# A change to a kernel

A Trainium2 kernel in Tile. Each change is traced through the code before it is run; then its result is given, and at the end why.

## The inputs

From the reference program:

~~~python
D_MODEL = 1024
BATCH = 1
SEQ = 1024
DEPTH = 1
HEAD_DIM = 64
NA_HEADS = 8
NA_WIDTH = NA_HEADS * HEAD_DIM
NA_KH = 8
NA_KW = 16
GRID_W = 64
SWA_Q_HEADS = 8
SWA_KV_HEADS = 2
SWA_WIDTH = SWA_Q_HEADS * HEAD_DIM
SWA_KV_WIDTH = SWA_KV_HEADS * HEAD_DIM
SWA_WINDOW = 128
SWA_BLOCK = 128
ROPE_THETA = 10000.0
MIX_WIDTH = NA_WIDTH + SWA_WIDTH
LN_EPS = 1e-5
MASK_VALUE = -1e30
SECTION_WIDTHS = (NA_WIDTH, NA_WIDTH, NA_WIDTH, NA_WIDTH, SWA_WIDTH, SWA_KV_WIDTH, SWA_KV_WIDTH, SWA_WIDTH)
IN_WIDTH = sum(SECTION_WIDTHS)
SPLIT_POINTS = tuple(sum(SECTION_WIDTHS[:i + 1]) for i in range(len(SECTION_WIDTHS) - 1))
DEEPNORM_ALPHA = (2.0 * DEPTH) ** 0.25
DEEPNORM_BETA = (8.0 * DEPTH) ** -0.25
kernel_name = "hymba_natten_swa_deepnorm_encoder"
_drawn_inputs = setup_inputs
def setup_inputs(seed: int = 0) -> dict:
    key = jax.random.key(seed)
    k_x, k_in, k_rpb, k_sink, k_out, k_g, k_b = jax.random.split(key, 7)
    x = jax.random.normal(k_x, (BATCH, SEQ, D_MODEL), jnp.float32)
    col_scale = jnp.concatenate([
        jnp.ones((2 * NA_WIDTH,), jnp.float32),
        jnp.full((NA_WIDTH,), DEEPNORM_BETA, jnp.float32),
        jnp.ones((NA_WIDTH + SWA_WIDTH + SWA_KV_WIDTH,), jnp.float32),
        jnp.full((SWA_KV_WIDTH,), DEEPNORM_BETA, jnp.float32),
        jnp.ones((SWA_WIDTH,), jnp.float32),
    ])
    w_in = jax.random.normal(k_in, (DEPTH, D_MODEL, IN_WIDTH), jnp.float32) * (D_MODEL ** -0.5) * col_scale
    rel_pos_bias = 0.02 * jax.random.normal(k_rpb, (DEPTH, NA_HEADS, 2 * NA_KH - 1, 2 * NA_KW - 1), jnp.float32)
    sink_logits = 0.5 * jax.random.normal(k_sink, (DEPTH, SWA_Q_HEADS), jnp.float32)
    w_out = jax.random.normal(k_out, (DEPTH, MIX_WIDTH, D_MODEL), jnp.float32) * (MIX_WIDTH ** -0.5) * DEEPNORM_BETA
    ln_gain = 1.0 + 0.02 * jax.random.normal(k_g, (DEPTH, D_MODEL), jnp.float32)
    ln_bias = 0.02 * jax.random.normal(k_b, (DEPTH, D_MODEL), jnp.float32)
    return {"x": x, "w_in": w_in, "rel_pos_bias": rel_pos_bias, "sink_logits": sink_logits,
            "w_out": w_out, "ln_gain": ln_gain, "ln_bias": ln_bias}
def setup_inputs(seed=0):
    import zlib
    import numpy as np
    out = dict(_drawn_inputs(seed))
    spreads = {}
    factors = {'rel_pos_bias': 64.0, 'sink_logits': 64.0, 'ln_gain': 7.316, 'ln_bias': 7.415}
    for name, (base, spread) in spreads.items():
        noise = np.random.default_rng([zlib.crc32(name.encode()), seed]).standard_normal(out[name].shape)
        drawn = base * np.exp(spread * noise) if base else spread * noise
        out[name] = __import__('jax').numpy.asarray(drawn.astype(out[name].dtype))
    for name, factor in factors.items():
        out[name] = (out[name] * factor).astype(out[name].dtype)
    return out
~~~

## The kernel

This version passes the check below. Parts that the changes do not touch are left out, as marked.

~~~python
from contextlib import ExitStack
import concourse.bass as bass
import concourse.tile as tile
from concourse import mybir
from concourse.masks import make_identity
F32 = mybir.dt.float32
F32R = mybir.dt.float32r
F16 = mybir.dt.float16
I32 = mybir.dt.int32
BF16 = mybir.dt.bfloat16
AF = mybir.ActivationFunctionType
ALU = mybir.AluOpType
S = 1024
D = 1024
HD = 64
GW = 64
ROWS = 16
KT = D // 128
ALPHA = 2.0 ** 0.25
EPS = 1e-5
NEG = -1e30
PSCALE = 2.0 ** 14
MSCALE = 2.0 ** -44
QSCALE = 2.0 ** -15
LTT, LPP, BP, BH, BR, ND, NA, NX, F1 = 1, 6, 2, 9, 5, 1, 1, 6, 0.2
NSPLIT, NP = 6, 2
ORDER = ["zb0", "z0", "zb1", "kb", "qb0", "z1", "qb1", "zb2", "qb2", "k0", "qb3", "zb3", "q0", "k1", "q1",
         "k2", "q2", "z2", "k3", "q3", "z3"]
NPRO = 6
NS = 21 - NPRO
NR = 8
FILL = ORDER[NPRO:]
FILL_AT = [0, 8, 17, 25, 33, 41, 49, 57, 66, 74, 81, 89, 97, 105, 112, 121, 123.5, 126, 128, 131, 136]
ZTAG = {"z3": "zv", "zb3": "zc", "z2": "zs", "zb1": "zd", "zb2": "ze"}
KO = (2, 3, 4, 5, 6, 7, 0, 1)
X1_AT = ((0,), (1,), (2,), (3, 4), (5,), (6, 7), (), ())
Z3_END = 119
WIN_AT = [186, 202, 218, 234]
VA_AT = [46, 49, 52, 55]
VA_STEP = [(0, 1, 1), (0, 1, 3), (1, 0, 1), (1, 0, 3)]
WO_TAG = ("wor", "wor", "raw", "raw") + ("wr",) * 5 + ("wor", "wor", "raw", "raw", "raw", "wr", "wr")
WO_SCAN = ((9, 2), (12, 4), (10, 6), (13, 8), (14, 10), (15, 13))
WO_PREV = {15: ("s", 9), 0: ("s", 10), 1: ("s", 15), 2: ("s", 12), 3: ("s", 13), 11: ("s", 14)}
WO_SCALE = 55
M_AT = [105, 112, 118, 120]
WO_AT = [67, 71, 75, 79, 84, 88, 93, 98]
WO_LD = [16, 22, 19, 25, 36, 39, 42, 45, 48, 112, 116, 28, 130, 130, 130, 130]
WP = 256
WIN0 = (0, 8, 24, 40)
WINW = (24, 32, 32, 24)
NROW = (11, 12)
NKEY = tuple(12 * w for w in WINW)
BOFF = (0, 23 * WINW[0], 23 * WINW[0], 23 * (WINW[0] + WINW[1]))
BTOT = 23 * (WINW[0] + WINW[1] + WINW[3])
ROPE_PERM = list(range(0, 16)) + list(range(32, 48)) + list(range(16, 32)) + list(range(48, 64))
SWAP = list(range(16, 32)) + list(range(0, 16))
def hybrid_block(ctx, tc, xT, x, wt, wv, wo, bias, sink, gain, lbias, cos, sin, bmask, out):
    nc = tc.nc
    PS = bass.MemoryType.PSUM
    const = ctx.enter_context(tc.tile_pool(name="const", bufs=1))
    big = ctx.enter_context(tc.tile_pool(name="big", bufs=8))
    wp = ctx.enter_context(tc.tile_pool(name="wp", bufs=3))
    zp = ctx.enter_context(tc.tile_pool(name="zp", bufs=1))
    dram = ctx.enter_context(tc.tile_pool(name="dram", bufs=1, space=bass.MemoryType.DRAM))
    ps2 = ctx.enter_context(tc.tile_pool(name="ps2", bufs=2, space=PS))
    ps1 = ctx.enter_context(tc.tile_pool(name="ps1", bufs=1, space=PS))
    def bank(tag):
        bufs = {"pj": 2, "s": 4, "t": 2}[tag]
        return (ps1 if bufs == 1 else ps2).tile([128, 512], F32, tag=tag, name=f"ps_{tag}", bufs=bufs)
    vd = dram.tile([4, S, 256], F16, name="vd")
    vwin = [dram.tile([4, ROWS, WINW[b] * 256], F16, name=f"vwin{b}") for b in range(4)]
    taken = [0]
    def big_tile(name, shape=(128, 2, 512), dt=F32R):
        n = taken[0]
        taken[0] += 1
        tag = "big" if n < 8 or 16 <= n < 24 or n >= 32 + NS else "big2"
        return big.tile(list(shape), dt, tag=tag, name=name)
    xh, xl, x16h, x16l = {}, {}, {}, {}
    for half in range(2):
        for k in range(KT):
            t = big_tile(f"x{half}{k}", dt=F32 if half else F32R)
            xh[half, k], xl[half, k] = t[:, 0, :], t[:, 1, :]
    zt = {}
    def zslot(name, tag="z"):
        return zp.tile([128, S], F32, tag=tag, name=name, bufs=3 if tag == "z" else 1)
    identf = const.tile([128, 128], F32, name="identf")
    make_identity(nc, identf)
    vb = zp.tile([128, 8, 2, 2, HD], F16, tag="zv", name="vb", bufs=1)
    vsc = const.tile([128, 1], F32, name="vsc")
    vrs = const.tile([128, 1], F32, name="vrs")
    zc = const.tile([128, 3], F32, name="zc")
    zi = const.tile([128, 2], F32, name="zi")
    mc = const.tile([128, 1], F32, name="mc")
    wom = const.tile([128, 16], F32, name="wom")
    wog = const.tile([128, 1], F32, name="wog")
    wos = const.tile([128, 1], F32, name="wos")
    yc = const.tile([128, 1], F32, name="yc")
    invt = const.tile([128, 2], F32, name="invt")
    NT = len(ORDER)
    unit = const.tile([128, 2], F32, name="unit")
    runit = const.tile([128, 2], F32, name="runit")
    xrs, xsc, wvs = unit[:, 0:1], runit[:, 0:1], runit[:, 1:2]
    vdq = const.tile([128, 1], F32, name="vdq")
    NW = NPRO + 1
    wm = const.tile([128, 2 * NPRO + NS], F32, name="wm")
    wg = const.tile([128, NW], F32, name="wg")
    wsc = const.tile([128, NW], F32, name="wsc")
    inv = const.tile([128, NW], F32, name="inv")
    sg = const.tile([128, 3], F32, name="sg")
    rsg = const.tile([128, 1], F32, name="rsg")
    junk = zp.tile([128, 2048], BF16, tag="ze", name="junk", bufs=1)
    warm = const.tile([128, 128], F16, name="warm")
    nc.vector.memset(warm, 0.0)
    ones = const.tile([128, 128], BF16, name="ones")
    nc.vector.memset(ones, 2.0 ** -13)
    bm = const.tile([128, 384], F32, name="bm")
    sk = const.tile([128, 8], F32, name="sk")
    nsk = const.tile([128, 8], F32, name="nsk")
    raws, parts, tiles = {}, {}, {}
    def stk(kind):
        if kind == "q":
            return tiles["kq"].tile([128, S], F16, tag="qs", name="qs", bufs=4)
        return tiles["kq"].tile([128, S], F16, tag="ks", name="ks", bufs=8)
    ENG = ("act", "dve", "pool", "sp")
    queues = {e: [] for e in ENG}
    clock = {"step": None}
    class Op:
        def __init__(self, eng, fn, deps, prio):
            self.eng, self.fn, self.deps, self.step = eng, fn, [d for d in deps if d is not None], None
            self.prio, self.born, self.lag = prio, clock["step"], 2 if eng == "sp" else 0
        def emit(self):
            self.fn()
            self.step = -1 if clock["step"] is None else clock["step"]
    def enq(eng, fn, *deps, prio=1, after=0):
        op = Op(eng, fn, deps, prio)
        if clock["step"] is not None:
            queues[eng].append(op)
        elif after:
            events.setdefault(ran[0] + after, []).append(op.emit)
        else:
            op.emit()
        return op
    ran, events = [0], {}
    def pop(eng, n, top=1, same=False):
        q = queues[eng]
        ready = [op for op in q if op.prio <= top and all(
            d.step is not None and d.step + d.lag < clock["step"] + (same and op.prio == 0 and d.eng == "act") for d in op.deps)]
        for op in sorted(ready, key=lambda op: op.prio)[:n]:
            q.remove(op)
            op.emit()
    def need(*ops):
        for op in ops:
            if op.step is None:
                need(*op.deps)
                queues[op.eng].remove(op)
                op.emit()
    NH = 2 * len(ORDER)
    NL = NH - 2 * NR
    def w_load(m):
        if m < NL:
            raw = wp.tile([128, 4, 128], F32, tag="wr", name=f"wr{m}", bufs=5)
            nc.sync.dma_start(raw, wt[m // 2, m % 2])
            raws[m] = raw
    def w_split(m):
        if m >= NH:
            return
        def hi():
            h = wp.tile([128, 4, 128], F16, tag="wh", name=f"wh{m}", bufs=4)
            l = wp.tile([128, 4, 128], F16, tag="wl", name=f"wl{m}", bufs=4)
            parts[m] = (h, l)
            nc.scalar.activation(h, raws[m], AF.Copy, scale=scale)
        def lo():
            h, l = parts[m]
            raw = raws.pop(m)
            nc.gpsimd.tensor_scalar(raw, raw, scale, 1.0, op0=ALU.mult, op1=ALU.mult)
            nc.gpsimd.tensor_sub(l, raw, h)
        g = min(m // 2, NPRO)
        scale = wsc[:, g:g + 1]
# ... lines 179 to 184 left out
    def w_scan(m):
        nc.scalar.activation(junk[:, :512], raws[m].rearrange("p k c -> p (k c)"), AF.Abs, accum_out=wm[:, m:m + 1])
# ... lines 187 to 189 left out
        ps = bank("t")
# ... lines 191 to 212 left out
    def own(kind, p, j):
        if (kind, p, j) not in stks:
            stks[kind, p, j] = stk(kind)
        return stks[kind, p, j]
    def split_hl(h, l, src, scaled, eng):
        def hi():
            if scaled:
                nc.scalar.activation(h(), src, AF.Copy, scale=QSCALE)
            else:
                nc.scalar.copy(h(), src)
        def lo():
            if scaled:
                nc.vector.scalar_tensor_tensor(l(), src, QSCALE, h(), op0=ALU.mult, op1=ALU.subtract)
            else:
                (nc.gpsimd if eng == "pool" else nc.vector).tensor_sub(l(), src, h())
        return hi, lo
    def split_q(p, half, src, dep=None):
        sl = slice(512 * half, 512 * half + 512)
        ops = []
# ... lines 232 to 240 left out
        return ops
    def split_k(p, half, src, dep=None):
        sl = slice(512 * half, 512 * half + 512)
        ops = []
# ... lines 245 to 250 left out
            def dup_(w, j=j, a=a, o=o):
                t = own(w, p, j)
                nc.gpsimd.tensor_copy(t[o, sl], t[a, sl])
# ... lines 254 to 260 left out
    def rope(ps, half):
        live = clock["step"] is not None
        sl = slice(512 * half, 512 * half + 512)
        eng, mul = ("pool", nc.gpsimd) if live else ("dve", nc.vector)
        raw = tiles["ap"].tile([128, 512], F32, tag="va", name="rp_raw", bufs=6)
        sw = tiles["ap"].tile([128, 512], F32, tag="va", name="rp_sw", bufs=6)
        o1 = enq("act", lambda: nc.scalar.activation(raw, ps, AF.Copy, scale=QSCALE), prio=0)
        o2 = enq("dve", lambda: nc.vector.stream_shuffle(sw, raw, SWAP), o1, after=2)
        o3 = enq(eng, lambda: mul.tensor_mul(raw, raw, tiles["cos"][:, sl]), o2, after=3)
        o4 = enq(eng, lambda: mul.tensor_mul(sw, sw, tiles["sin"][:, sl]), o2, after=3)
        o5 = enq(eng, lambda: mul.tensor_add(raw, raw, sw), o3, o4, after=4)
        return raw, o1, o5
# ... lines 273 to 300 left out
    def z_col(e):
        i = 0 if e in (4, 0, 5) else 1 if e == 1 else 2
        return zc[:, i:i + 1]
    groups = []
    def new_group():
        if len(groups) >= 2:
            need(*groups[-2])
        return bank("pj")
# ... lines 309 to 336 left out
    def run_to(c):
        while ran[0] < c:
            pump(1)
            ran[0] += 1
            for fn in events.pop(ran[0], ()):
                fn()
    def pump(n):
        while n > 0 and fill:
            try:
                next(fill[0])
                n -= 1
            except StopIteration:
                fill.pop(0)
    ordered = ExitStack()
    with ExitStack() as vctx:
        vp = vctx.enter_context(tc.tile_pool(name="vp", bufs=2))
        vw = vctx.enter_context(tc.tile_pool(name="vw", bufs=1))
        wvh, wvl = [], []
        wvm = vw.tile([128, KT], F32, name="wvm")
        ps = bank("t")
        for _ in range(26):
            nc.tensor.matmul(ps[:, :128], warm, warm, start=True, stop=True)
        wraw, xraw, nst = {}, {}, [0]
        def wv_stage(k):
            nst[0] += 1
            return vp.tile([128, 640], F32, tag=("wvr", "vt")[(nst[0] - 1) // 3 % 2], name="wvraw", bufs=3)
        def load_x(half, k, cuts=(0, 512)):
            raw = xraw[k] = vp.tile([128, 512], F32, tag="xr", name="xraw", bufs=4)
            for a, b in zip(cuts, cuts[1:]):
                nc.sync.dma_start(raw[:, a:b], xT[half, k, :, a:b])
                yield
            for a, b in zip(cuts, cuts[1:]):
                (nc.scalar.copy if len(cuts) == 2 else nc.vector.tensor_copy)(xh[half, k][:, a:b], raw[:, a:b])
                yield
            for a, b in zip(cuts, cuts[1:]):
                nc.vector.tensor_sub(xl[half, k][:, a:b], raw[:, a:b], xh[half, k][:, a:b].bitcast(F32))
                yield
        def load_wv(k, cuts=(0, 640)):
            raw = wraw[k] = wv_stage(k)
            for a, b in zip(cuts, cuts[1:]):
                nc.sync.dma_start(raw[:, a:b], wv[k, :, a:b])
                yield
            h = vw.tile([128, 640], F32R, name=f"wvh{k}")
            l = vw.tile([128, 640], F32R, name=f"wvl{k}")
            wvh.append(h)
            wvl.append(l)
            for a, b in zip(cuts, cuts[1:]):
                nc.scalar.copy(h[:, a:b], raw[:, a:b])
                yield
            for a, b in zip(cuts, cuts[1:]):
                (nc.gpsimd if k >= 6 else nc.vector).tensor_sub(l[:, a:b], raw[:, a:b], h[:, a:b].bitcast(F32))
                yield
        def first_tiles():
            xr = vp.tile([128, 512], F32, tag="xr", name="xraw", bufs=4)
            wr = wv_stage(0)
            h = vw.tile([128, 640], F32R, name="wvh0")
            l = vw.tile([128, 640], F32R, name="wvl0")
            wvh.append(h)
            wvl.append(l)
            for a in (0, 256):
                if a == 0:
                    nc.sync.dma_start(wr[:, :320], wv[0, :, :320])
                nc.sync.dma_start(xr[:, a:a + 256], xT[0, 0, :, a:a + 256])
            nc.sync.dma_start(wr[:, 320:], wv[0, :, 320:])
            xa, xb = xh[0, 0], xl[0, 0]
            for a in range(2):
                xs, ws = slice(256 * a, 256 * a + 256), slice(320 * a, 320 * a + 320)
                nc.scalar.copy(h[:, ws], wr[:, ws])
                nc.vector.tensor_copy(xa[:, xs], xr[:, xs])
                nc.vector.tensor_sub(xb[:, xs], xr[:, xs], xa[:, xs].bitcast(F32))
                nc.vector.tensor_sub(l[:, ws], wr[:, ws], h[:, ws].bitcast(F32))
        def wv_sum(k):
            nc.scalar.activation(junk[:, :640], wvh[k].bitcast(F32), AF.Abs, accum_out=wvm[:, k:k + 1])
        def interleave(*gens):
            gens = list(gens)
            while gens:
                gens = [g for g in gens if next(g, g) is not g]
        def v_mms(ps, t, a, k, passes=(0, 1, 2)):
            ts = slice(128 * (t % 4), 128 * (t % 4) + 128)
            cs = slice(320 * a, 320 * a + 320)
            for i in passes:
                if t < 4:
                    lh, rh = ((xh[0, k], wvh[k]), (xl[0, k], wvh[k]), (xh[0, k], wvl[k]))[i]
                else:
                    (xa, xb), (wa, wb) = (x16h[1, k], x16l[1, k]), wv16[k]
                    lh, rh = ((xa, wa), (xb, wa), (xa, wb))[i]
                ko = KO if t >= 4 else range(KT)
                nc.tensor.matmul(ps[:, :320], lh[:, ts], rh[:, cs],
                                 start=(k == ko[0] and i == 0), stop=(k == ko[-1] and i == 2))
        AXX = mybir.AxisListType.X
        xm = const.tile([128, 16], F32, name="xm")
        def x_max(half, k):
            i = 8 * half + k
            nc.vector.tensor_reduce(xm[:, i:i + 1], xh[half, k] if half else xh[half, k].bitcast(F32), axis=AXX, op=ALU.max,
                                    apply_absolute_value=True)
        def x1_load(k):
            nc.sync.dma_start(xh[1, k], xT[1, k])
        least = vw.tile([32, 2], F32, name="least")
        nc.gpsimd.memset(least[:, 0:1], 2.0 ** -16)
        nc.gpsimd.memset(least[:, 1:2], 2.0 ** -30)
        def scales():
            g2 = vw.tile([128, 2], F32, name="g2")
            ta, tb = (vw.tile([128, 2, 32], F32, name=f"t{n}") for n in "ab")
            m4 = vw.tile([32, 2, 4], F32, name="m4")
# ... lines 441 to 452 left out
        wq = [zslot(f"wq{i}") for i in range(3)] + [zslot("wq3", "zc"), zslot("wq4", "zs"), zslot("wq5", "zd")]
        wq = [t.bitcast(F16)[:, 640 * i:640 * i + 640] for t in wq for i in range(3)]
        wv16 = [(wq[2 * k], wq[2 * k + 1]) for k in range(KT)]
        def wv_again(k):
            wraw[k] = wv_stage(k)
            nc.sync.dma_start(wraw[k], wv[k])
        def wv_hi(k):
            nc.scalar.activation(wv16[k][0], wraw[k], AF.Copy, scale=wvs)
        def wv_lo(k):
            h, l = wv16[k]
            nc.vector.scalar_tensor_tensor(l, wraw.pop(k), wvs, h, op0=ALU.mult, op1=ALU.subtract)
            if k in (2, 3):
                wv_again(k - 2)
        def x0_again(k):
            xraw[k] = vp.tile([128, 512], F32, tag="xr", name="xraw2", bufs=4)
            nc.sync.dma_start(xraw[k], xT[0, k])
        def x16_part(half, k):
            raw = xh[1, k] if half else xraw.pop(k)
            if (half, k) not in x16h:
                for j in (k // 2,) if half else (2, 3, 0, 1):
                    t = big_tile(f"xf{half}{2 * j}", (128, 2, 2, 512), F16)
                    for i in range(2):
                        x16h[half, 2 * j + i], x16l[half, 2 * j + i] = t[:, i, 0, :], t[:, i, 1, :]
            h, l = x16h[half, k], x16l[half, k]
            nc.scalar.activation(h, raw, AF.Copy, scale=xsc)
            nc.vector.scalar_tensor_tensor(l, raw, xsc, h, op0=ALU.mult, op1=ALU.subtract)
            if not half and k >= 4:
                x0_again(k - 4)
        v32 = [vw.tile([128, 640], F32, name=f"v32_{t}") for t in range(8)]
        vm = vw.tile([128, 8], F32, name="vm")
        def v_out(ps, t, a, eng="act"):
            cs = slice(320 * a, 320 * a + 320)
            if t >= 4:
                nc.scalar.activation(v32[t][:, cs], ps[:, :320], AF.Copy, scale=vdq)
            else:
                (nc.scalar.copy if eng == "act" else nc.vector.tensor_copy)(v32[t][:, cs], ps[:, :320])
        def v_max(t):
            nc.vector.tensor_reduce(vm[:, t:t + 1], v32[t], axis=AXX, op=ALU.max, apply_absolute_value=True)
        tags = ("pj", "pj", "s", "s", "t", "t", "s", "s")
        banks = [bank(t) for t in tags]
        ordered.enter_context(tc.manual_schedule())
        first_tiles()
        interleave(load_x(0, 1), load_wv(1))
        for k in range(KT):
            if k + 2 < KT:
                gens = load_x(0, k + 2), load_wv(k + 2)
                for i in range(2):
                    for g in gens:
                        next(g)
            for j in X1_AT[k]:
                x1_load(j)
            wv_sum(k)
# ... lines 505 to 510 left out
            for a in range(2):
                for ts in ((0, 1), (2, 3)) if k == 0 else ((0, 1, 2, 3),) if k < KT - 1 else ((0,), (1,), (3,), (2,)):
                    for ps in (0,), (1,), (2,):
                        for t in ts:
                            v_mms(banks[2 * t + a], t, a, k, ps)
        x_max(0, 7)
        x_max(1, 6)
        x_max(1, 7)
        scales()
        for m in range(5):
            w_load(m)
        nc.sync.dma_start(bm, bmask)
        nc.sync.dma_start(sk, sink)
        def ahead(i):
            if i < KT:
                k = KO[i]
                wv_hi(k)
                x16_part(1, k)
                wv_lo(k)
        wv_hi(KO[0])
        x16_part(1, KO[0])
        for i, eng in ((0, "act"), (2, "act"), (6, "dve"), (1, "dve"), (3, "act"), (7, "act")):
            v_out(banks[i], i // 2, i % 2, eng)
        wv_lo(KO[0])
        ahead(1)
        v_out(banks[4], 2, 0)
        ahead(2)
        v_out(banks[5], 2, 1)
        nc.vector.tensor_mul(vdq, unit[:, 0:1], unit[:, 1:2])
        part = {i: bank(tags[i]) for i in (0, 1, 2, 3, 6, 7)}
        for i, k in enumerate(KO):
            ahead(i + 3)
            if 1 <= i < 5:
                w_scan(i - 1)
            if i >= 3:
                x16_part(0, (i + 1) % KT)
            for ps in ((0,), (1,), (2,)) if i < 2 else ((0, 1, 2),):
                for a in range(2):
                    for t in (0, 1, 3):
                        v_mms(part[2 * t + a], 4 + t, a, k, ps)
            if i in (4, 6):
                w_scale(i // 2 - 2)
# ... lines 553 to 555 left out
        def sum_load(i):
            if i < NS:
                sums[i] = big_tile(f"ws{i}", (128, 2, 4, 128), F32)
                nc.sync.dma_start(sums[i], wt[NPRO + i].rearrange("h p k c -> p h k c"))
        for i in range(4):
            sum_load(i)
        for t in (0, 1, 3):
            for a in range(2):
                v_out(part[2 * t + a], 4 + t, a)
        nc.vector.tensor_scalar_mul(nsk, sk, -1.0)
        for a in range(2):
            ps = bank(tags[4 + a])
            for k in KO:
                v_mms(ps, 6, a, k)
# ... lines 570 to 580 left out
        v_max(6)
        def table_load(nm, src, tag):
            tiles[nm] = zslot(nm, tag)
            nc.sync.dma_start(tiles[nm], src)
        vg = vw.tile([128, 1], F32, name="vg")
        def v_scale():
            nc.vector.tensor_reduce(vg, vm, axis=AXX, op=ALU.max)
            ps = bank("s")
            nc.tensor.transpose(ps[:, :128], vg.to_broadcast([128, 128]), identf)
            nc.vector.tensor_reduce(vg, ps[:, :128], axis=AXX, op=ALU.max)
            nc.vector.tensor_scalar_max(vg, vg, 2.0 ** -100)
            nc.vector.tensor_scalar(vg.bitcast(I32), vg.bitcast(I32), 0x7F800000, None, op0=ALU.bitwise_and)
            nc.vector.tensor_scalar_mul(vsc, vg, 2.0 ** -14)
            nc.vector.reciprocal(vrs, vsc)
            nc.vector.tensor_scalar_mul(vsc, vsc, 1.0 / PSCALE)
        vts = {}
        def v_part(t):
            if t > 0:
                vt, v3 = vts.pop(t - 1)
                nc.vector.scalar_tensor_tensor(vt[:, :, 1, :], v3, vrs, vt[:, :, 0, :], op0=ALU.mult, op1=ALU.subtract)
                nc.vector.tensor_copy(vb[:, t - 1], vt[:, 8:10])
                nc.sync.dma_start(
                    vd[:, 128 * (t - 1):128 * t, :].rearrange("q p e -> p q e"),
                    vt[:, 0:8].rearrange("p (q h) i e -> p q (h i e)", h=2))
            if t < 8:
                vt = vp.tile([128, 10, 2, HD], F16, tag=("vt", "wvr")[t % 2], name=f"vt{t}", bufs=3)
                v3 = v32[t].rearrange("p (h e) -> p h e", e=HD)
                nc.scalar.activation(vt[:, :, 0, :], v3, AF.Copy, scale=vrs)
                vts[t] = vt, v3
        def sum_w(i):
            t, c = sums[i].rearrange("p h k c -> p (h k c)"), 2 * NPRO + i
            if i >= NS - NR:
                for h in range(2):
                    raws[2 * (NPRO + i) + h] = sums[i][:, h]
            if i not in (1, 4, 7):
                nc.scalar.activation(junk[:, :1024], t, AF.Abs, accum_out=wm[:, c:c + 1])
            else:
                nc.vector.tensor_reduce(wm[:, c:c + 1], t, axis=AXX, op=ALU.add, apply_absolute_value=True)
            sum_load(i + 4)
        def at(c, fn, *a):
            events.setdefault(c, []).append(lambda: fn(*a))
        at(16, v_scale)
        at(20, table_load, "cos", cos, "zc")
# ... lines 624 to 628 left out
        at(219, w_scale, NPRO)
        fill.extend(project(n) for n in ORDER[:NPRO])
        run_to(100)
    rawp = ctx.enter_context(tc.tile_pool(name="rawp", bufs=3, reuse_waits="tile"))
    actx = ExitStack()
    tiles["kq"] = actx.enter_context(tc.tile_pool(name="kq", bufs=4, reuse_waits="tile"))
    ap = actx.enter_context(tc.tile_pool(name="ap", bufs=3, reuse_waits="tile"))
    tiles["ap"] = ap
    va = {}
    def window(b):
        bulk["last"] = bulk["step"]
        nc.sync.dma_start(vwin[b], vd.rearrange("q (r c) e -> q r (c e)", c=GW)[
            :, :, 256 * WIN0[b]:256 * (WIN0[b] + WINW[b])])
    def gather_v(p, b):
        w = WINW[b]
        t = ap.tile([128, 4, 256], F16, tag="va", name=f"va{p}_{b}", bufs=6)
        bulk["last"] = bulk["step"]
        nc.sync.dma_start(t[:4 * w], vwin[b][p].rearrange("(g i) (c e) -> (i c) g e", g=4, e=256))
        va[p, b] = t
    def unit_list():
        us = []
        for p in range(4):
            for j in range(2):
                for i in range(8):
                    us.append(("b", p, j, i, i % 2 == 1))
        for p in range(4):
            for j in range(2):
                for b in range(4):
                    for half in range(2):
                        us.append(("a", p, j, (b, half), half == 1))
        return us
    units = unit_list()
    split = [ap.tile([128, 3, 2, 128], F16, name=f"split{i}", bufs=1) for i in range(NSPLIT)]
    sns = [ap.tile([128, 388], F32, name=f"sn{i}", bufs=1) for i in range(2)]
    for t in split:
        nc.gpsimd.memset(t, 0.0)
    LD = 7
    bulk = {"last": None, "step": None}
    st = {}
    on = {}
    def geom(u):
        g, p, j, t, _ = u
        if g == "a":
            b, half = t
            w = WINW[b]
            return NKEY[b], [4 * w] * 3
        lo, hi = max(t - 1, 0), min(t + 2, 8)
        return 128 * (hi - lo), [128] * (hi - lo)
    def stage_load(u, i):
        g, p, j, t, _ = u
        n, _c = geom(u)
        if g == "a":
            b, half = t
            if half == 0 and b != 2:
                bulk["last"] = clock["step"] + 1
                bt = ap.tile([128, 23 * WINW[1]], F32, tag="bs", name="bias", bufs=BR)
                o, m = BOFF[b], 23 * WINW[b]
                nc.sync.dma_start(bt[:, :m], bias[2 * p + j, :, o:o + m])
                bv = bt[:, :m]
                ld = Op("sp", None, [], 1)
                ld.step = i
                op = enq("pool", lambda: nc.gpsimd.tensor_scalar(bv, bv, rsg, -1.0, op0=ALU.mult, op1=ALU.mult),
                         ld, prio=0)
                st["bias"] = bt, op
            o = 11 * WINW[b] * half
            st[u, "b"] = st["bias"][0][:, o:o + NROW[half] * WINW[b]], st["bias"][1]
    def stage_qk(u):
        g, p, j, t, _ = u
        n, _c = geom(u)
        ps = bank("s")
        m, end = n, 384
        if g == "a":
            b, half = t
            m, end = NROW[half] * WINW[b], 384 if half else 384 - WINW[1]
            q = stks["q", p, j][:, 512 * half + 128 * b:512 * half + 128 * b + 128]
            sl = [stks[w, p, j].rearrange("p (r c) -> p r c", c=GW)[
                :, 4 * half:4 * half + NROW[half], WIN0[b]:WIN0[b] + WINW[b]] for w in ("kh", "kl")]
            bias_t, op = st.pop((u, "b"))
            need(op)
            init = 3e38
        else:
            q = stks["q", f"b{p}", j][:, 128 * t:128 * t + 128]
            lo = max(t - 1, 0) * 128
            kv = p // 2
            sl = [stks[w, "b", kv][:, lo:lo + n] for w in ("kh", "kl")]
            bias_t = bm[:, 128 if t == 0 else 0:(128 if t == 0 else 0) + n]
            h = 2 * p + j
            init = nsk[:, h:h + 1]
        nc.tensor.matmul(ps[:, :m], q, sl[0], start=True, stop=False)
        nc.tensor.matmul(ps[:, :m], q, sl[1], start=False, stop=True)
        s0 = sns[units.index(u) % 2]
        sn = s0[:, end - m:]
        if g == "b" and t < 2:
            nc.vector.tensor_copy(s0[:, 384:385], nsk[:, h:h + 1])
        elif units.index(u) == 64:
            nc.vector.memset(s0[:, 384 - WINW[1]:384], -NEG)
        nm = ap.tile([128, 1], F32, tag="nm", name="nm", bufs=6)
        c = min(p, 1) if g == "b" else 2
        nc.vector.tensor_tensor_reduce(sn[:, :m], ps[:, :m], bias_t, sg[:, c:c + 1], init,
                                       op0=ALU.add, op1=ALU.min, accum_out=nm)
        st[u, "sn"] = sn
        st[u, "ps"] = ps
        st[u, "nm"] = nm
    def stage_exp(u):
        n, _c = geom(u)
        m = n + 1 if u[0] == "b" else n
        sn, nm = st.pop((u, "sn")), st.pop((u, "nm"))
        pt = st.pop((u, "ps"))
        k = units.index(u) % 4
        if k == 0:
            st["sm"] = ap.tile([128, 4], F32, tag="sm", name="sm", bufs=4)
        sm = st["sm"]
        st[units.index(u) // 4, "sm"] = sm
        nc.scalar.activation(pt[:, :m], sn[:, :m], AF.Exp, bias=nm, scale=-1.0, accum_out=sm[:, k:k + 1])
        st[u, "p"] = pt
    def stage_tr(u):
        g, p, j, t, _ = u
        n, ch = geom(u)
        pt = st.pop((u, "p"))
        c, m = ch[0], len(ch)
        hl = split[units.index(u) % NSPLIT]
        src = pt[:, :n].rearrange("p (k c) -> p k c", c=c)
        nc.scalar.activation(hl[:, :m, 0, :c], src, AF.Copy, scale=PSCALE)
        nc.vector.scalar_tensor_tensor(hl[:, :m, 1, :c], src, PSCALE, hl[:, :m, 0, :c],
                                       op0=ALU.mult, op1=ALU.subtract)
        tr = ap.tile([128, 6, 128], F16, tag="tr", name="tr", bufs=BH)
        nc.sync.dma_start(tr[:, :2 * m, :], hl[:, :m].rearrange("p k i c -> p (k i c)"), transpose=True)
        st[u, "tr"] = tr
    def quad(q):
        g, p, j, t, _ = units[4 * q]
        return g, p, j, t // 4 if g == "b" else t[0] // 2
    def stage_pv(q):
        ps = st[q, "o"] = bank("t")
        for m in range(4):
            u = units[4 * q + m]
            g, p, j, t, _ = u
            n, ch = geom(u)
            tr = st.pop((u, "tr"))
            c = ch[0]
            mms = []
            for i in range(len(ch)):
                if g == "a":
                    b, half = t
                    v = [va[p, b][:c, i + half, 128 * j + 64 * e:128 * j + 64 * e + 64] for e in range(2)]
                else:
                    v = [vb[:, max(t - 1, 0) + i, p // 2, e, :] for e in range(2)]
                ph, pl = tr[:c, 2 * i, :], tr[:c, 2 * i + 1, :]
                mms += [(ph, v[0]), (ph, v[1]), (pl, v[0])]
            for i, (a, b_) in enumerate(mms):
                nc.tensor.matmul(ps[:, HD * m:HD * m + HD], a, b_, start=(i == 0), stop=(i == len(mms) - 1))
    def stage_on(q):
        g, p, j, h = quad(q)
        ps = st.pop((q, "o"))
        ri = ap.tile([128, 4], F32, tag="ri", name="ri", bufs=4)
        nc.vector.reciprocal(ri, st.pop((q, "sm")))
        if j == 0:
            on[g, p, h] = ap.tile([128, 4, 2, HD], F32, tag="on", name="on", bufs=2)
        nc.vector.tensor_mul(on[g, p, h][:, :, j, :], ps[:, :4 * HD].rearrange("p (m e) -> p m e", e=HD),
                             ri.unsqueeze(2).to_broadcast([128, 4, HD]))
    def stage_ot(q):
        g, p, j, h = quad(q)
        if j == 0:
            return
        need(*stk_ops.get(f"zb{p}" if g == "b" else f"z{p}", ()))
        ps = bank("t")
        o = on.pop((g, p, h))
        for i in range(4):
            nc.tensor.transpose(ps[:, 128 * i:128 * i + 128], o[:, i].rearrange("p h e -> p (h e)"), identf)
        if g == "b":
            z = zt[4 + p][:, 512 * h:512 * h + 512]
            nc.vector.scalar_tensor_tensor(z, ps, z_col(4 + p), z, op0=ALU.mult, op1=ALU.mult)
        else:
            for i in range(2):
                b = 2 * h + i
                z = zt[p].rearrange("p (r c) -> p r c", c=GW)[:, :, 16 * b:16 * b + 16]
                src = ps[:, 256 * i:256 * i + 256].rearrange("p (r c) -> p r c", c=16)
                nc.vector.scalar_tensor_tensor(z, src, z_col(p), z, op0=ALU.mult, op1=ALU.mult)
    for b in range(4):
        at(WIN_AT[b], window, b)
    run_to(48 * NPRO)
    fill.extend(project(n) for n in FILL)
    FILL_N = [48] * len(FILL) + [9, 9, 6, 12, 24]
    pumped = [0]
    def pump_to(u):
        n = 0
        for k, c in enumerate(FILL_N):
            u0, u1 = FILL_AT[k], FILL_AT[k + 1]
            n += int(c * min(max((u - u0) / (u1 - u0), 0), 1))
        pump(n - pumped[0])
        pumped[0] = max(n, pumped[0])
    mh, ml = {}, {}
    EO = (4, 5, 6, 7, 0, 1, 2, 3)
    def m_alloc(e):
        if e >= 4:
            t = big_tile(f"m{e}", (128, 2, S), F16)
        else:
            t = tiles["fp"].tile([128, 2, S], F16, tag="m", name=f"m{e}", bufs=4)
        mh[e], ml[e] = t[:, 0, :], t[:, 1, :]
    def m_split(e, sl, hi, lo):
        hi(mh[e][:, sl], zt[e][:, sl])
        lo(ml[e][:, sl], zt[e][:, sl], mh[e][:, sl])
    WO_SEQ = [(e, a) for a in range(2) for e in EO[:4]] + [(e, a) for e in EO[4:] for a in range(2)]
    wo_parts = {}
    wo_raw = {}
    def wo_load(n, scan=False):
        tag = ("wor" if n in (9, 10, 15) else "raw") if scan else WO_TAG[n]
        pool, bufs = (rawp, 3) if tag == "raw" else (wp, {"wr": 5, "wor": 2}[tag])
        raw = pool.tile([128, 512], F32, tag=tag, name=f"wor{n}", bufs=bufs)
        e, a = WO_SEQ[n]
        nc.sync.dma_start(raw, wo[e, :, 512 * a:512 * a + 512])
        wo_raw[("s", n) if scan else n] = raw
    wo_ops = {}
    def wo_scan(n, scan=False):
        def act():
            raw = wo_raw.pop(("s", n))
            nc.scalar.activation(raw, raw, AF.Abs, accum_out=wom[:, n:n + 1])
        def dve():
            nc.vector.tensor_reduce(wom[:, n:n + 1], wo_raw[n], axis=mybir.AxisListType.X, op=ALU.add,
                                    apply_absolute_value=True)
        load = load_ops["wo", ("s", n) if scan else n]
        wo_ops["s", n] = enq("act", act, load) if scan else enq("dve", dve, load)
    def wo_scale():
        need(*[wo_ops["s", n] for n in range(16)])
        ps = bank("t")
        nc.tensor.matmul(ps[:, :16], ones, wom.bitcast(BF16)[:, 1::2], start=True, stop=True)
        nc.vector.tensor_reduce(wog, ps[:, :16], axis=mybir.AxisListType.X, op=ALU.max)
        nc.vector.tensor_scalar_max(wog, wog, 2.0 ** -30)
        nc.vector.tensor_scalar(wog.bitcast(I32), wog.bitcast(I32), 0x7F800000, None, op0=ALU.bitwise_and)
        nc.vector.tensor_scalar(wos.bitcast(I32), wog.bitcast(I32), 0x7F800000, None, op0=ALU.bitwise_xor)
        nc.vector.tensor_scalar(yc, wog, mc, 1.0, op0=ALU.mult, op1=ALU.mult)
    def wo_split(n):
        def hi():
            if n % 2 == 0:
                if n < 8:
                    t = big_tile(f"wo{n}", (128, 2, 2, 512), F16)
                else:
                    t = tiles["fp"].tile([128, 2, 2, 512], F16, tag="wo", name=f"wo{n}", bufs=4)
                for i in range(2):
                    wo_parts[n + i] = [t[:, i, 0, :], t[:, i, 1, :]]
            if hi_eng == "act":
                nc.scalar.activation(wo_parts[n][0], wo_raw[n], AF.Copy, scale=wos)
            else:
                nc.vector.tensor_scalar_mul(wo_parts[n][0], wo_raw[n], wos)
        def lo():
            h, l = wo_parts[n]
            raw = wo_raw.pop(n)
            if q == "dve":
                nc.vector.scalar_tensor_tensor(l, raw, wos, h, op0=ALU.mult, op1=ALU.subtract)
            else:
                nc.gpsimd.tensor_scalar(raw, raw, wos, 1.0, op0=ALU.mult, op1=ALU.mult)
                nc.gpsimd.tensor_sub(l, raw, h)
# ... lines 880 to 885 left out
    def m_queue(e):
        m_alloc(e)
        m_ops[e] = []
        for h in (slice(0, 512), slice(512, S)):
            o = enq("act", lambda h=h: nc.scalar.copy(mh[e][:, h], zt[e][:, h]))
            m_ops[e].append(enq("pool", lambda h=h: nc.gpsimd.tensor_sub(
                ml[e][:, h], zt[e][:, h], mh[e][:, h]), o))
    LT, LP = LTT, LPP
    LO = LP + 4
    Q30 = LP + 3 + 4 * (len(units) // 4 - 2)
    NU = len(units)
    def out_mms(t, a, ps, es, c=(0, 512)):
        o, w = c
        ts, cs = slice(128 * t, 128 * t + 128), slice(o, o + w)
        ps = ps[:, o:o + w]
# ... lines 901 to 910 left out
    def out_head(ts, es, tag):
        for t in ts:
            if tag == "pj":
                obank[t, 0] = new_group()
                groups.append([])
            elif tag is not None:
                obank[t, 0] = bank(tag)
        for e in es:
            for t in ts:
                yield from out_mms(t, 0, obank[t, 0], [e])
    def final():
        actx.close()
        fp = ctx.enter_context(tc.tile_pool(name="fp", bufs=2, reuse_waits="tile"))
        eps = fp.tile([128, 1], F32, name="eps", bufs=1)
# ... lines 925 to 937 left out
        def x_load(t):
            if t < 8:
                xrs[t] = fp.tile([128, D], F32, tag="xr", name="xr", bufs=NX)
                nc.sync.dma_start(xrs[t], x[t])
                nc.scalar.activation(xrs[t], xrs[t], AF.Copy, scale=ALPHA)
        def residual(t, a, ps, c=(0, 512)):
            if a == 0:
                stats[t] = fp.tile([128, 8, 6], F32, tag="stats", name="stats")
            o, w = c
            xv = xrs[t][:, 512 * a + o:512 * a + o + w]
            nc.vector.scalar_tensor_tensor(xv, ps[:, o:o + w], yc, xv, op0=ALU.mult, op1=ALU.add)
            b = 128 if t == 7 else 512
            for i in range(w // b):
                nc.vector.bn_stats(stats[t][:, (512 * a + o) // b + i, :], xv[:, b * i:b * i + b])
        def row_stats(t):
            mv = fp.tile([128, 2], F32, tag="mv", name="mv")
            nc.vector.bn_aggr(mv, stats[t][:, :8 if t == 7 else 2, :])
            sd = fp.tile([128, 1], F32, tag="sd", name="sd")
            nc.scalar.activation(sd, mv[:, 1:2], AF.Sqrt, bias=eps)
            return mv, sd
        def row_scale(mv, sd):
            rstd = fp.tile([128, 1], F32, tag="rstd", name="rstd")
            nc.vector.reciprocal(rstd, sd)
            nmr = fp.tile([128, 1], F32, tag="nmr", name="nmr")
            nc.vector.scalar_tensor_tensor(nmr, mv[:, 0:1], -1.0, rstd, op0=ALU.mult, op1=ALU.mult)
            return rstd, nmr
        HP, H0, H1 = slice(0, WP), slice(WP, WP + 256), slice(WP + 256, 1024)
        def norm_ahead(t):
            nc.gpsimd.tensor_mul(xrs[t][:, HP], xrs[t][:, HP], gb[:, HP])
        def norm_last(t):
# ... lines 968 to 973 left out
            dr, dn = (fp.tile([128, 128], F32, name=n, bufs=1) for n in ("dr", "dn"))
# ... lines 975 to 984 left out
        def norm(t):
# ... lines 986 to 995 left out
            nc.gpsimd.tensor_add(xr[:, h1], xr[:, h1], bb[:, h1])
            nc.sync.dma_start(out[ts, h1], xr[:, h1])
        for t in range(NX):
            x_load(t)
        def finish(t, a, ps):
            residual(t, a, ps)
            halves.setdefault(t, set()).add(a)
            for n in range(normed[0], t + 1):
                if n < 7 and len(halves.get(n, ())) == 2:
                    norm(n)
                    x_load(n + NX)
                    normed[0] += 1
        halves, normed = {}, [0]
        for t, tag in ((0, "t"), (1, "t"), (2, "s")):
            obank[t, 1] = bank(tag)
            list(out_mms(t, 1, obank[t, 1], EO[:4]))
        for e in EO[4:]:
            for t, a in sorted(obank):
                list(out_mms(t, a, obank[t, a], [e]))
                if e == EO[-1]:
                    finish(t, a, obank[t, a])
        tags = iter(("pj", "t", "pj", "t", "s", "s", "s", "s"))
        for t, a in ((3, 1), (4, 1), (5, 0), (5, 1), (6, 0), (6, 1)):
            ps = bank(next(tags))
            list(out_mms(t, a, ps, EO))
            finish(t, a, ps)
        ps = bank(next(tags))
        list(out_mms(7, 0, ps, EO))
        residual(7, 0, ps)
        pn = bank("t")
        norm_ahead(7)
        for c, tag in (((0, 256), "s"), ((256, 128), "pj"), ((384, 128), "pj")):
            ps = bank(tag)
            list(out_mms(7, 1, ps, EO, c))
            residual(7, 1, ps, c)
        with tc.manual_schedule():
            norm_last(7)
    fill.extend((out_head((0,), EO[:3], "pj"), out_head((1,), EO[:3], "pj"),
                 out_head((0, 1), EO[3:4], None), out_head((2,), EO[:4], "s"),
                 out_head((3, 4), EO[:4], "s")))
    gain_tile = []
    def gain_load():
        gain_tile.append(zslot("gb"))
        nc.sync.dma_start(gain_tile[0], gain.partition_broadcast(128))
    clock["step"] = 0
    for i in range(-LD, NU + LO):
        if 0 <= i + LD < NU:
            stage_load(units[i + LD], i)
        if i < 0:
            continue
# ... lines 1046 to 1048 left out
        if i in VA_AT:
            gather_v(0, VA_AT.index(i))
        for n, at_ in WO_SCAN:
            if at_ == i:
                load_ops["wo", ("s", n)] = enq("sp", lambda n=n: wo_load(n, True), wo_ops.get(WO_PREV.get(n) if n == 15 else None))
                wo_scan(n, True)
        for n in range(16):
            if WO_LD[n] == i:
# ... lines 1057 to 1061 left out
        if i == WO_SCALE:
            wo_scale()
        for n in range(len(WO_AT)):
            if WO_AT[n] == i:
                wo_split(n)
        if i == 131:
            enq("sp", gain_load, *m_ops[4])
        if i in M_AT:
            m_queue(4 + M_AT.index(i))
        if bulk["last"] != i or (queues["sp"] and i - queues["sp"][0].born > 2):
            pop("sp", 1 if i < 118 else 3)
        if i < NU:
            u = units[i]
            if u[3] in (0, 4):
                need(*stk_ops[f"b{u[1]}", u[2], u[3] // 4])
            if u[3] == (0, 0):
                need(*stk_ops[u[1], u[2], 0], *stk_ops[u[1], u[2], 1])
            stage_qk(u)
        q, m = divmod(i - LP - 3, 4)
        if i >= Q30 + 2:
            q, m = (NU // 4 - 2, i - Q30 - 2) if i < Q30 + 4 else divmod(i - LP - 3, 4)
        elif i >= Q30:
            q, m = -1, 0
        if m == 0 and 0 <= q - 1 < NU // 4:
            stage_ot(q - 1)
        if m == 0 and 0 <= q < NU // 4:
            stage_pv(q)
        if i > Z3_END:
            pop("dve", 1, 0)
        if 0 <= i - LT < NU:
            stage_tr(units[i - LT])
        pop("act", 1, 0)
        pump_to(i + F1)
        if 0 <= q < NU // 4:
            g, p, j, h = quad(q)
            if g == "a" and p < 3 and (j, h, m) in VA_STEP:
                gather_v(p + 1, VA_STEP.index((j, h, m)))
        if m == 1 and 0 <= q < NU // 4:
            stage_on(q)
        pop("dve", ND if i < M_AT[1] else 2, same=True)
        if i < NU:
            stage_exp(units[i])
        pop("act", NA if i < M_AT[0] and len(queues["act"]) < 5 else 2)
        pop("pool", NP)
        pump_to(i + 1)
    pump(10 ** 6)
# ... lines 1108 to 1111 left out
def _host(inputs):
# ... lines 1113 to 1135 left out
    for half in range(2):
        for b in (0, 1, 3):
            r, c = rr + 8 * half, cc + 16 * b
            kr = np.repeat(np.arange(NROW[half]) + 4 * half, WINW[b])
            kc = np.tile(np.arange(WINW[b]) + WIN0[b], NROW[half])
# ... lines 1141 to 1154 left out
    sg = np.tile(np.repeat([-1.0, 1.0], 16), 2)
    arr["cos"] = np.tile(c[f], (2, 1)).astype(np.float32)
    arr["sin"] = np.tile(s[f] * sg[:, None], (2, 1)).astype(np.float32)
    d = np.arange(384)[None, :] - 128 - np.arange(128)[:, None]
    arr["bmask"] = np.where(np.abs(d) <= 128, 0.0, NEG).astype(np.float32)
    return arr
_NAMES = ["xT", "x", "wt", "wv", "wo", "bias", "sink", "gain", "lbias", "cos", "sin", "bmask"]
def kernel(**inputs):
# ... lines 1163 to 1167 left out
    for name in _NAMES:
        a = host[name]
        arrays[f"in_{name}"] = a
        args.append(nc.dram_tensor(f"in_{name}", a.shape, mybir.dt.from_np(a.dtype), kind="ExternalInput").ap())
    o = nc.dram_tensor("out_0", (1024, 1024), F32, kind="ExternalOutput").ap()
    with tile.TileContext(nc, schedule_with_timeline_sim=True) as tc, ExitStack() as ctx:
        hybrid_block(ctx, tc, *args, o)
    r = run_bass_kernel_spmd(nc, [arrays], core_ids=[0])
    return r.results[0]["out_0"].reshape(1, 1024, 1024)
~~~

## The check

Each version is built for the chip and then run in the instruction-level simulator with its race detector on. The run must end, and the outputs must be finite and agree with the reference within bounds. A version can fail by a data race, a semaphore race, a deadlock, NaN or inf, wrong values, a read of memory that it has not written, or a refusal by the build. The simulator fills memory that was never written with NaN and refuses most reads of bytes that still belong to an earlier tile. Tile gives a tile its slot at its first write; tiles of one tag take their slots in the order in which the code first writes them, while other ready work may be reordered; a deadlock over slots is found when the kernel is built.

## Change 1, to the kernel above

~~~diff
--- before.py
+++ after.py
@@ -22,8 +22,8 @@
 PSCALE = 2.0 ** 14
 MSCALE = 2.0 ** -44
 QSCALE = 2.0 ** -15
-LTT, LPP, BP, BH, BR, ND, NA, NX, F1 = 1, 6, 2, 9, 5, 1, 1, 6, 0.2
-NSPLIT, NP = 6, 2
+LTT, LPP, BP, BH, BR, ND, NA, NX, F1 = 1, 6, 2, 4, 5, 1, 1, 6, 0.2
+NSPLIT, NP = 3, 2
 ORDER = ["zb0", "z0", "zb1", "kb", "qb0", "z1", "qb1", "zb2", "qb2", "k0", "qb3", "zb3", "q0", "k1", "q1",
          "k2", "q2", "z2", "k3", "q3", "z3"]
 NPRO = 6
@@ -63,10 +63,16 @@
     zp = ctx.enter_context(tc.tile_pool(name="zp", bufs=1))
     dram = ctx.enter_context(tc.tile_pool(name="dram", bufs=1, space=bass.MemoryType.DRAM))
     ps2 = ctx.enter_context(tc.tile_pool(name="ps2", bufs=2, space=PS))
-    ps1 = ctx.enter_context(tc.tile_pool(name="ps1", bufs=1, space=PS))
+    halves_s = []
+    def pair_bank():
+        return ps2.tile([128, 2, 512], F32, tag="s", name="ps_s", bufs=2)
     def bank(tag):
-        bufs = {"pj": 2, "s": 4, "t": 2}[tag]
-        return (ps1 if bufs == 1 else ps2).tile([128, 512], F32, tag=tag, name=f"ps_{tag}", bufs=bufs)
+        if tag == "s":
+            if not halves_s:
+                t = pair_bank()
+                halves_s.extend((t[:, 0, :], t[:, 1, :]))
+            return halves_s.pop(0)
+        return ps2.tile([128, 512], F32, tag=tag, name=f"ps_{tag}", bufs=2)
     vd = dram.tile([4, S, 256], F16, name="vd")
     vwin = [dram.tile([4, ROWS, WINW[b] * 256], F16, name=f"vwin{b}") for b in range(4)]
     taken = [0]
@@ -489,7 +495,7 @@
         def v_max(t):
             nc.vector.tensor_reduce(vm[:, t:t + 1], v32[t], axis=AXX, op=ALU.max, apply_absolute_value=True)
         tags = ("pj", "pj", "s", "s", "t", "t", "s", "s")
-        banks = [bank(t) for t in tags]
+        banks = {i: bank(tags[i]) for i in (0, 1, 2, 6, 3, 7, 4, 5)}
         ordered.enter_context(tc.manual_schedule())
         first_tiles()
         interleave(load_x(0, 1), load_wv(1))
@@ -537,7 +543,7 @@
         ahead(2)
         v_out(banks[5], 2, 1)
         nc.vector.tensor_mul(vdq, unit[:, 0:1], unit[:, 1:2])
-        part = {i: bank(tags[i]) for i in (0, 1, 2, 3, 6, 7)}
+        part = {i: bank(tags[i]) for i in (0, 1, 2, 6, 3, 7)}
         for i, k in enumerate(KO):
             ahead(i + 3)
             if 1 <= i < 5:
@@ -658,7 +664,7 @@
                         us.append(("a", p, j, (b, half), half == 1))
         return us
     units = unit_list()
-    split = [ap.tile([128, 3, 2, 128], F16, name=f"split{i}", bufs=1) for i in range(NSPLIT)]
+    split = [ap.tile([128, 6, 2, 128], F16, name=f"split{i}", bufs=1) for i in range(NSPLIT)]
     sns = [ap.tile([128, 388], F32, name=f"sn{i}", bufs=1) for i in range(2)]
     for t in split:
         nc.gpsimd.memset(t, 0.0)
@@ -695,7 +701,9 @@
     def stage_qk(u):
         g, p, j, t, _ = u
         n, _c = geom(u)
-        ps = bank("s")
+        if units.index(u) % 2 == 0:
+            st["pair"] = pair_bank()
+        ps = st["pair"][:, units.index(u) % 2, :]
         m, end = n, 384
         if g == "a":
             b, half = t
@@ -728,6 +736,7 @@
                                        op0=ALU.add, op1=ALU.min, accum_out=nm)
         st[u, "sn"] = sn
         st[u, "ps"] = ps
+        st[units.index(u) // 2, "pair"] = st["pair"]
         st[u, "nm"] = nm
     def stage_exp(u):
         n, _c = geom(u)
@@ -740,20 +749,33 @@
         sm = st["sm"]
         st[units.index(u) // 4, "sm"] = sm
         nc.scalar.activation(pt[:, :m], sn[:, :m], AF.Exp, bias=nm, scale=-1.0, accum_out=sm[:, k:k + 1])
-        st[u, "p"] = pt
-    def stage_tr(u):
-        g, p, j, t, _ = u
-        n, ch = geom(u)
-        pt = st.pop((u, "p"))
-        c, m = ch[0], len(ch)
-        hl = split[units.index(u) % NSPLIT]
-        src = pt[:, :n].rearrange("p (k c) -> p k c", c=c)
-        nc.scalar.activation(hl[:, :m, 0, :c], src, AF.Copy, scale=PSCALE)
-        nc.vector.scalar_tensor_tensor(hl[:, :m, 1, :c], src, PSCALE, hl[:, :m, 0, :c],
-                                       op0=ALU.mult, op1=ALU.subtract)
-        tr = ap.tile([128, 6, 128], F16, tag="tr", name="tr", bufs=BH)
-        nc.sync.dma_start(tr[:, :2 * m, :], hl[:, :m].rearrange("p k i c -> p (k i c)"), transpose=True)
-        st[u, "tr"] = tr
+    def stage_tr(k):
+        pt = st.pop((k, "pair"))
+        two = [units[2 * k], units[2 * k + 1]]
+        hl = split[k % NSPLIT]
+        tr = ap.tile([128, 12, 128], F16, tag="tr", name="tr", bufs=BH)
+        sizes = [geom(u) for u in two]
+        if sizes[0] == sizes[1]:
+            n, ch = sizes[0]
+            c, m = ch[0], len(ch)
+            parts_ = [(pt[:, :, :n].rearrange("p u (k c) -> p u k c", c=c),
+                       hl.rearrange("p (u k) i c -> p u k i c", u=2)[:, :, :, :, :c], slice(None))]
+            at_ = (0, 3)
+        else:
+            at_ = (0, 3) if sizes[0][0] > sizes[1][0] else (3, 0)
+            parts_ = []
+            for j in range(2):
+                n, ch = sizes[j]
+                o, m = at_[j], len(ch)
+                parts_.append((pt[:, j, :n].rearrange("p (k c) -> p k c", c=128), hl[:, o:o + m], None))
+        for src, dst, f in parts_:
+            h, l = (dst[:, :, :, 0, :], dst[:, :, :, 1, :]) if f is not None else (dst[:, :, 0, :], dst[:, :, 1, :])
+            nc.scalar.activation(h, src, AF.Copy, scale=PSCALE)
+            nc.vector.scalar_tensor_tensor(l, src, PSCALE, h, op0=ALU.mult, op1=ALU.subtract)
+        w = 2 * (len(sizes[0][1]) + len(sizes[1][1]))
+        nc.sync.dma_start(tr[:, :w, :], hl.rearrange("p k i c -> p (k i c)")[:, :128 * w], transpose=True)
+        for j in range(2):
+            st[two[j], "tr"] = tr[:, 2 * at_[j]:]
     def quad(q):
         g, p, j, t, _ = units[4 * q]
         return g, p, j, t // 4 if g == "b" else t[0] // 2
@@ -1088,8 +1110,8 @@
             stage_pv(q)
         if i > Z3_END:
             pop("dve", 1, 0)
-        if 0 <= i - LT < NU:
-            stage_tr(units[i - LT])
+        if 0 <= i - LT < NU and (i - LT) % 2 == 1:
+            stage_tr((i - LT) // 2)
         pop("act", 1, 0)
         pump_to(i + F1)
         if 0 <= q < NU // 4:
~~~

### Trace

1. The diff, hunk by hunk.
 - `BH` goes from 9 to 4 and `NSPLIT` from 6 to 3 (tags `tr` and `split{i}`).
 - `ps1` is removed. `pair_bank()` allocates `[128, 2, 512]` F32 under tag `s` with `bufs=2`. `bank("s")` hands out halves from the list `halves_s`. `pj` and `t` keep two buffers each.
 - `banks` becomes a dict, and it and `part` are filled in the order 0,1,2,6,3,7(,4,5).
 - `split` tiles become `[128, 6, 2, 128]`.
 - `stage_qk` takes a pair on each even unit, indexes it by parity and records `st[k, "pair"]`.
 - `stage_tr` handles two units: one scaled copy and one subtract if their sizes are equal (two of each if not), and one transpose into a `[128, 12, 128]` tile.
 - The main loop calls `stage_tr((i - LT) // 2)` when `i - LT` is odd.

2. PSUM space. A pair is 2*512*4 = 4096 B, which is two banks. Two pairs are 4 banks, and with `pj` 2 and `t` 2 the total is 8, exactly the capacity. Each half is one whole 2 KiB bank, so each matmul (at most 512 columns) stays inside one bank, and its `start=True` clears bits only there.

3. SBUF. `split` was 6*1536 = 9216 B and is now 3*3072 = 9216 B. `tr` was 9*1536 = 13824 B and is now 4*3072 = 12288 B. There is no growth.

4. Are the layouts of the new `stage_tr` right?
 - Group b, units t=0,1: sizes are 256 and 384, so `at_ = (3, 0)`. Unit 1 fills chunks 0..2 and unit 0 fills chunks 3..4. `w = 2*(2+3) = 10`, so 1280 columns cover chunks 0..4. The views are `tr[:, 6:]` and `tr[:, 0:]`.
 - t=2,3: equal at 384, six chunks, `w = 12`.
 - t=6,7: 384 and 256, `at_ = (0, 3)`, `w = 10`.
 - Group a: both halves of one window have `NKEY[b]`, so sizes are equal, with c = 96 or 128 and three chunks each. Columns 96..127 hold memset zeros or older finite values and land in rows that `tr[:c, ...]` skips.
 `stage_pv` reads `tr[:c, 2 * i, :]` and `2 * i + 1`, matching the chunk and hi/lo order. The layout holds.

5. Is every source element of the merged copy written? For a half 0, the matmul writes 11w columns, but `stage_exp` writes `pt[:, :n]` with n = 12w, taking the `-NEG` columns of `s0`. For b it writes n+1. Units 2k and 2k+1 get their exp at i=2k and 2k+1, and the pair is transposed at i=2k+2. All bytes are written first.

6. Are the operands legal? The source pattern has free dims [2][k][c], three of them, and the destination has three. `scalar_tensor_tensor` has one PSUM input (`src`) and one SBUF input (`h`). A ScalarE read across two PSUM banks is allowed: the Trainium skill's page "Advanced Engine Details and Errata" states that one instruction may read several banks. The transpose is 2-byte, from `nc.sync`, into SBUF. The skill does not give a limit at 12 blocks.

7. Does `BH = 4` suffice? `stage_pv(q)` runs at i=4q+9 and reads pairs 2q and 2q+1. By then pairs up to 2q+3 are transposed (i=4q+8), so four are alive. Pair 2q+4 comes at i=4q+10, after the read. At the tail, `Q30 = 129` delays quad 30 to i=131, but pair 63 is transposed at i=128 into the slot of pair 59, which `stage_pv(29)` read at i=125. Enough.

8. Prologue halves. `banks` yields pairs {2,6} and {3,7}. The `v_out` order 0,2,6,1,3,7 drains all of them before `part` is first written, and `part` uses {2,6} and {3,7} again. `halves_s` is empty after each. `scales` is partly left out. It runs while all eight banks are held by `banks`, so a new PSUM tile there would already have starved the earlier version. Both `part` pairs are drained by the `v_out` loop over t in (0,1,3).

9. What of the other callers of `bank("s")`? `v_scale` runs at event 16 with `ps = bank("s")`. The list is empty, so a fresh pair V is allocated, `halves_s` gets two halves and the first is popped. One half, V[:, 1, :], stays in the list. `v_scale` writes and reads only V[:, 0, :].

10. Who takes V[:, 1, :]? `stage_qk` no longer calls `bank("s")`; it calls `pair_bank()` directly. `w_scale` and `wo_scale` use `bank("t")`, and `new_group` uses `"pj"`. The next printed caller is `out_head((2,), EO[:4], "s")` in the last fills, started by `FILL_AT` at about i=128. So `obank[2, 0]` is the second half of V, with its first matmul near i=128. V's release depends on all its accessors, so V keeps its slot from event 16 to the end of row tile 2 in `final`.

11. Main loop with V held, one free slot of two.
 - i=0: `stage_qk(0)` takes pair 0 into the free slot; exp(0).
 - i=1: qk(1) uses the second half; exp(1).
 - i=2: `stage_qk(units[2])` allocates pair 1 and its matmul is the first write. Pair 0 is still to be read by `stage_tr(0)`, which comes later in the same trip. V is waiting for a matmul at about i=128. No slot is free.

12. Could `stage_tr(0)` still run ahead and free pair 0? On VectorE the code places the `tensor_tensor_reduce` of unit 2 before the `scalar_tensor_tensor` of `stage_tr(0)`. The region is entered with `ordered.enter_context(tc.manual_schedule())`, and no printed line closes `ordered` before the loop. Vector's queue is strict FIFO, so in code order the reduce of unit 2 waits for its matmul. That matmul waits for pair 0's slot, and the slot waits for the subtract of `stage_tr(0)` behind the reduce. This is a cycle. V's own release also lies behind it, as `out_head` matmuls follow on the in-order TensorE stream.

13. Does a hidden line take the odd half? `project`, `evac` and a few loop lines are not fully printed. Their visible bank source is `new_group` (`pj`). A hidden second `bank("s")` in the prologue would even the count; no printed line shows one.

14. Tail, were it reached: `out_head` for 2, 3 and 4 and the `final` calls take halves in order with earlier readers drained. Nothing further arises there.

15. Weighing. Layout, space, `tr` depth and operand rules close. The fault met first is the leftover half from `v_scale`. It pins one of only two pair slots, while the loop needs two pairs in flight at i=2. Under the manual order this is certain on every schedule, and the slot cycle would be found while the kernel is built. The forecast is a deadlock. The doubt is an unseen odd use of `bank("s")`, or the order having been released before the loop.

Verdict before the run: it deadlocks (chance of passing: 17 in 100).

### Result

The version deadlocked.

~~~text
DeadlockException: Deadlock detected!
Tile ps_s_1515 (needed by I-1516, InstMatmult from kernel.py::725) is waiting for a slot of tag 's' of pool 'ps2' (bufs=2); all of that tag's slots are held by ps_s_1486, ps_s_898.
If the tiles on a line above must be live at the same time, raise bufs= for their tag or give some of them another tag.
  line 1195, in kernel: with tile.TileContext(nc, schedule_with_timeline_sim=True) as tc, ExitStack() as ctx:
~~~

## Trying a fix

Steps 9 to 12 hold. `ps_s_898` is likely `v_scale`'s pair, pinned by its leftover half; `ps_s_1486` is pair 0, and `ps_s_1515`, needed by matmul I-1516, is pair 1, with `bufs=2`. The leftover half must be dropped before the unit loop.

~~~diff
--- before.py
+++ after.py
@@ -1060,4 +1060,5 @@
         gain_tile.append(zslot("gb"))
         nc.sync.dma_start(gain_tile[0], gain.partition_broadcast(128))
+    halves_s.clear()
     clock["step"] = 0
     for i in range(-LD, NU + LO):
~~~

With the list empty, the pair of `v_scale` ends at its last read, and pair k+1 takes the slot of pair k-1, transposed at i=2k. `out_head` for row tile 2 first allocates after `stage_tr(63)` at i=128; tiles 3, 4 and `obank[2, 1]` fill two pairs exactly, and `final` then takes drained ones. PSUM totals stay the same. The risk is the so far unrun twelve-block transpose, the multi-dimensional operands, or a left-out line. Chance of passing: 80 in 100.

The patched version passed the check.

The run confirms that with `halves_s` emptied the build finds no deadlock and the check passes; the patched version was not run on a chip. The patch cures the fault for the check and gives up only an unused half. The cause's "must be dropped before the unit loop" is too strong: `v_scale` could take `pair_bank()[:, 0, :]` itself. The pass does not show which left-out lines call `bank("s")`.

## Why change 1 failed

The rule is that a tile keeps its slot until its last accessor, and every half of a pair counts as that tile. It comes from Tile's slot allocation, and the message shows both slots held. Before the change, tag `s` had four single-bank tiles, so the bank of `v_scale` was released after its own reduce and no later phase could inherit a part of it.

On a chip. The build stops while the instructions are being ordered, so no program exists and nothing reaches a chip.

The trace in hindsight. Steps 9 to 12 decided it, and the run bears them out. It also settles the doubt of step 13, that a hidden `bank("s")` might even the count. Step 12 rested on `ordered` still being open, which no printed line shows.

Step 14 is false: "Nothing further arises there". With the leftover half given to `obank[2, 0]`, tiles 3 and 4 fill a second pair, and `obank[2, 1]` in `final` needs, in code order, a third while the first two still accumulate (not run). Whether that would deadlock turns on whether the order is still fixed there, which no printed line shows. The patched version does not have this: `obank[2, 0]`, `obank[3, 0]`, `obank[4, 0]` and `obank[2, 1]` fill exactly two pairs.

To carry over. When single PSUM tiles become halves of a shared tile, count the takers of halves in order across every phase: an odd count leaves a half whose later user pins the whole slot. Repeat the count at the tail, where a shift by one half can demand another pair.
